# A change to a kernel

A Trainium2 kernel in raw Bass. Each change is traced through the code before it is run; then its result is given, and at the end why.

## The inputs

From the reference program:

~~~python
D_MODEL = 1024
BATCH = 1
SEQ = 1024
DEPTH = 1
DEC_BATCH = 8
DEC_SEQ = 4
PAST_LEN = 8192
PAGE_SIZE = 128
CONV_WIDTH = D_MODEL
CONV_K = 3
GDN_HEADS = 8
GDN_DK = 128
GDN_DV = 128
GDN_CONV_K = 4
GDN_CHUNK = 64
GDN_QK = GDN_HEADS * GDN_DK
GDN_V = GDN_HEADS * GDN_DV
GDN_CONV_CH = 2 * GDN_QK + GDN_V
MEM_TOKENS = 256
MEM_HEADS = 4
MEM_HEAD_DIM = D_MODEL // MEM_HEADS
MEM_Q = MEM_HEADS * MEM_HEAD_DIM
PEER_HEADS = 8
PEER_N_KEYS = 128
PEER_N_EXPERTS = PEER_N_KEYS * PEER_N_KEYS
PEER_D_KEY = 256
PEER_D_HALF = PEER_D_KEY // 2
PEER_TOPK = 16
PEER_BLOCK = 256
N_BRANCHES = 3
EPS = 1e-6
SPLITS = (CONV_WIDTH, CONV_WIDTH, CONV_WIDTH,
          GDN_QK, GDN_QK, GDN_V, GDN_V, GDN_HEADS, GDN_HEADS,
          MEM_Q, N_BRANCHES * D_MODEL)
IN_COLS = 3 * CONV_WIDTH + 2 * GDN_QK + 2 * GDN_V + 2 * GDN_HEADS + MEM_Q + N_BRANCHES * D_MODEL
kernel_name = 'hybrid_conv_gdn_mem_peer_step'
~~~

The reference program's inputs, by name, type and shape:

~~~text
x_prompt: float32 [1, 1024, 1024]
x_sample: float32 [8, 4, 1024]
mem_prompt: float32 [1, 256, 1024]
cache_mem_k: float32 [1, 8, 256, 4, 256]
cache_mem_v: float32 [1, 8, 256, 4, 256]
state_conv: float32 [1, 8, 2, 1024]
state_gdn_conv: float32 [1, 8, 3, 3072]
state_gdn: float32 [1, 8, 8, 128, 128]
norm_mix_g: float32 [1, 1024]
w_in: float32 [1, 1024, 11280]
conv_w: float32 [1, 3, 1024]
gdn_conv_w: float32 [1, 4, 3072]
gdn_a_log: float32 [1, 8]
gdn_dt_bias: float32 [1, 8]
gdn_norm_g: float32 [1, 128]
mem_norm_g: float32 [1, 1024]
w_mem_kv: float32 [1, 1024, 2048]
w_br_conv: float32 [1, 1024, 1024]
w_br_gdn: float32 [1, 1024, 1024]
w_br_mem: float32 [1, 1024, 1024]
w_out: float32 [1, 1024, 1024]
norm_ffn_g: float32 [1, 1024]
peer_w_q: float32 [1, 1024, 2048]
peer_sub_keys: float32 [1, 2, 8, 128, 128]
peer_u: float32 [1, 16384, 1024]
peer_v: float32 [1, 16384, 1024]
final_norm_g: float32 [1024]
~~~

## The kernel

This version passes the check below. Parts that the changes do not touch are left out, as marked.

~~~python
import math
from contextlib import ExitStack
import concourse.bass as bass
from concourse import mybir
P = 128
F32 = mybir.dt.float32
F32R = mybir.dt.float32r
I32 = mybir.dt.int32
U32 = mybir.dt.uint32
ALU = mybir.AluOpType
ACT = mybir.ActivationFunctionType
X = mybir.AxisListType.X
ds = bass.ds
D = 1024
KT = D // P
TP = 1024
NB, TS = 8, 4
NS = NB * TS
N = TP + NS
NCH = 3
CH = N // NCH
NT = 9
CK, GK = 3, 4
H = 8
M = 256
# ... lines 26 to 41 left out
def chunk(c):
    return slice(c * CH, (c + 1) * CH)
class Weights:
    def __init__(self, nc, ctx, name, slots_of=None, side=None):
        def sem(n):
            return nc.alloc_semaphore(f"{name}_{n}")
        if slots_of:
            self.raw, self.high, self.low = slots_of.raw, slots_of.high, slots_of.low
        else:
            self.allocate(nc, ctx, name, side)
        self.landed = [sem("landed0"), sem("landed1")]
        self.high_made = sem("high_made")
        self.low_made = sem("low_made")
        self.product_done = sem("product_done")
        self.passed = sem("passed")
    def allocate(self, nc, ctx, name, side):
        self.raw = ctx.enter_context(nc.sbuf_tensor(name + "_raw", [P, 2, KT, P], F32, side=side))
        self.high = [ctx.enter_context(nc.sbuf_tensor(f"{name}_high{s}", [P, KT, P], F32R, side=side)) for s in range(2)]
        self.low = [ctx.enter_context(nc.sbuf_tensor(f"{name}_low{s}", [P, KT, P], F32R, side=side)) for s in range(2)]
def load_weights(sp, wt, dram, column, w, s, first=False):
# ... lines 62 to 66 left out
def cut_weights(pool, wt, s, turn, w, first=False):
    pool.wait_ge(wt.landed[s], 16 * turn + 16)
    if not first:
        pool.wait_ge(wt.product_done, w - 1)
        pass_waits(pool, wt.passed)
    pool.tensor_copy(wt.high[s][:, :, :], wt.raw[:, s, :, :]).then_inc(wt.high_made, 1)
    pool.wait_ge(wt.high_made, w + 1)
    pool.tensor_tensor(wt.low[s][:, :, :], wt.raw[:, s, :, :], wt.high[s][:, :, :].bitcast(F32),
                       ALU.subtract).then_inc(wt.low_made, 1)
def multiply(pe, wt, high, low, banks, s, rows=P, cut=None, each=None):
    for n in range(NCH):
        for kk in range(KT):
            if cut and n == 0:
                pe.wait_ge(cut[0], cut[1] + kk + 1)
            if each:
                pe.wait_ge(each, KT * n + kk + 1)
            for a, b in ((wt.high[s], high), (wt.high[s], low), (wt.low[s], high)):
                last = pe.matmul(banks[0:rows, n, 0:CH], a[:, kk, 0:rows], b[:, kk, chunk(n)],
                                 start=(kk == 0 and a is wt.high[s] and b is high),
# ... lines 86 to 91 stand in the diff
    def did(self, instruction):
        instruction.then_inc(self.sem, 1)
# ... lines 94 to 102 left out
RING = 6
K_LAG = 2
def start_up(nc, k, io, tmp, xT, high, low, wt, w_ab, w_ab_high, w_ab_low, kT, v_rows, mem_flat):
# ... lines 106 to 112 left out
    with ExitStack() as ctx:
        def sb(name, shape):
            return ctx.enter_context(nc.sbuf_tensor("su_" + name, shape, F32))
# ... lines 116 to 130 left out
        landed = [sem(f"landed{s}") for s in range(RING)]
# ... lines 132 to 136 left out
        mem_normed, normed, high_made, low_made = sem("mem_normed"), sem("normed"), sem("high_made"), sem("low_made")
        product_done, kv_kept, kv_turned, rows_kept, kv_out = (
            sem("product_done"), sem("kv_kept"), sem("kv_turned"), sem("rows_kept"), sem("kv_out"))
# ... lines 140 to 226 left out
        def _(pe):
# ... lines 228 to 234 left out
            def turn(kind, t):
                arrive(kind, t)
                size = P if kind == "mem" else x_size[t]
                for half in range(2):
                    q = 2 * t + half + (0 if kind == "mem" else 2 * MT)
                    bank_free(q)
                    for c in range(4):
                        at = (4 * half + c) * P
                        last = pe.transpose(ps_t[:, q % 3, c * P:c * P + size], slot(kind, t)[0:size, at:at + P],
                                            k["ident"][0:size, 0:size])
                    last.then_inc(turned, 1)
# ... lines 246 to 398 left out
        def _(dve):
# ... lines 400 to 428 left out
            for q in range(2 * MT):
                dve.wait_ge(turned, q + 1)
                t, half = q // 2, q % 2
# ... lines 432 to 477 left out
def project_in(nc, k, io, tmp, high, low, wt, w_ab_high, w_ab_low):
# ... lines 479 to 485 left out
    with ExitStack() as ctx:
        def sb(name, shape, dt=F32):
            return ctx.enter_context(nc.sbuf_tensor(name, shape, dt))
        def sem(name):
            return nc.alloc_semaphore(name)
        ps = ctx.enter_context(nc.psum_tensor("p_in", [P, 2, 4, 512], F32))
# ... lines 492 to 536 left out
        def _(pe):
# ... lines 538 to 561 left out
            def turn_states(q):
                g, half = q // 2, q % 2
# ... lines 564 to 628 left out
        def _(dve):
# ... lines 630 to 713 left out
            for q in range(8):
                g, half = q // 2, q % 2
# ... lines 716 to 718 left out
                at = (max(g - 1, 0) * KT + 4 * half) * P
                dve.tensor_copy(dst[:, at:at + 512], ps[0:rows, q % 2, 3, :]).then_inc(states_kept, 1)
SCALE = (D // MH) ** -0.5
def load_cache(sp, io, cache, cache_in, name, b):
# ... lines 723 to 728 stand in the diff
        self.scalar, self.vector, self.vector_end = scalar, vector, vector_end
        self.soft, self.stored, self.s_summed, self.s_out_kept = soft, stored, s_summed, s_out_kept
def attend(nc, k, io, tmp, kT, v_rows, q, qs, q_in, qs_in, banks, cache, rest):
    tiles = TP // P
    R = MH * TS
    with ExitStack() as ctx:
        def sb(name, shape, dt=F32):
            return ctx.enter_context(nc.sbuf_tensor("at_" + name, shape, dt))
        def sem(name):
            return nc.alloc_semaphore("at_" + name)
        probs = sb("probs", [P, 2, MH, M])
# ... lines 740 to 743 left out
        keysT = sb("keysT", [P, 2, KT, M])
        s_probs = sb("s_probs", [P, M])
# ... lines 746 to 753 left out
        rows_kept, rows_turned = sem("rows_kept"), sem("rows_turned")
        zeroed, padded, s_turned, s_kept_dve, s_kept_act, s_scored, s_summed, s_out_kept, s_stored, soft = (
# ... lines 756 to 771 stand in the diff
            for b in range(2):
                load_cache(sp, io, cache, cache_in, "cache_mem_k", b)
# ... lines 774 to 799 left out
        def tensor(pe):
# ... lines 801 to 809 left out
            def turn(t):
                pe.wait_ge(normed, t + 1)
                if t:
                    pe.wait_ge(kept, t)
                for b in range(MH * MT):
                    last = pe.transpose(probs_turned[:, b, :], probs[:, t % 2, b // MT, (b % MT) * P:(b % MT + 1) * P], k["ident"][:, :])
                last.then_inc(turned, 1)
# ... lines 817 to 970 left out
HG = H // 2
# ... lines 972 to 976 left out
def gates_and_samples(nc, k, io, tmp, high, low, wt, w0, q, qs, q_in, qs_in):
    tiles = 3 * KT
    chunks = tiles * NCH
# ... lines 980 to 983 left out
    with ExitStack() as ctx:
        def sb(name, shape, dt=F32):
            return ctx.enter_context(nc.sbuf_tensor("gs_" + name, shape, dt))
# ... lines 987 to 991 left out
        upto, after = sb("upto", [NS, NS]), sb("after", [NS, NS])
# ... lines 993 to 1010 left out
        ps = ctx.enter_context(nc.psum_tensor("gs_ps", [P, 4, 512], F32))
# ... lines 1012 to 1022 left out
        o_copied, o_part, intra_done, o_made, o_squared, o_rooted, o_inverted, o_normed, o_turned, y_made = (
# ... lines 1024 to 1029 left out
        def wide(b, rows=slice(0, NS)):
# ... lines 1031 to 1092 left out
        def _(pe):
# ... lines 1094 to 1110 left out
            def turn(out, src, n):
                for h in range(HS):
                    last = pe.transpose(out[:, h, :], src[:, h, :], k["ident"][0:n, 0:n])
                return last
# ... lines 1115 to 1275 left out
        def _(dve):
            dve.tensor_tensor(upto[:, :], k["upto"][0:NS, 0:NS], k["same_seq"][:, :], ALU.mult).then_inc(cut, 1)
            dve.tensor_tensor(after[:, :], k["after"][0:NS, 0:NS], k["same_seq"][:, :], ALU.mult).then_inc(cut, 1)
# ... lines 1279 to 1293 left out
            def half(hf):
# ... lines 1295 to 1347 left out
                dve.scalar_tensor_tensor(out=y[:, :, :], in0=small(3, 0, P), scalar=k["gdn_gain"][:, 0:1], in1=of(z, hf),
                                         op0=ALU.mult, op1=ALU.mult).then_inc(y_made, 1)
# ... lines 1350 to 1362 left out
def delta_prompt(nc, k, io, tmp, first, first_in, wt, at, banks8, dead):
    chunks = TP // P
    NL = len(LEVELS)
    HALF = P // 2
# ... lines 1367 to 1369 left out
    with ExitStack() as ctx:
        def sb(name, columns=P):
            return [ctx.enter_context(nc.sbuf_tensor(f"dp_{name}{g}", [P, HG, columns], F32)) for g in range(2)]
        def over_dead(n, name):
            return [nc.alloc_sbuf_tensor_at(f"dp_{name}{g}", [P, HG, P], F32, offset=dead + (2 * n + g) * 4 * HG * P) for g in range(2)]
        def one(name, shape):
            return ctx.enter_context(nc.sbuf_tensor("dp_" + name, shape, F32))
# ... lines 1377 to 1384 left out
        upto_q = one("upto_q", [P, P])
        steps = one("steps", [P, P])
        decays_q = one("decays_q", [P, NT, H])
# ... lines 1388 to 1390 left out
        R = sb("R", HALF)
        v_in = sb("v_in")
        k_out, read, v_new, o_state, o, o_sq = (
            over_dead(n, name) for n, name in enumerate(("k_out", "read", "v_new", "o_state", "o", "o_sq")))
        logs, norms = one("logs", [P, 2, H]), one("norms", [P, 2, H])
        k_length, k_power = one("k_length", [P, H]), one("k_power", [P, H])
# ... lines 1397 to 1403 stand in the diff
        names = ("totalled exp_made masked zeroed upto_made steps_made decays_made squared summed logged o_logged "
                 "norms_made o_inverted shifted g_stepped g_ready scaled o_scaled diffed raised beta_weighed weighted gram attn_done attn_kept "
                 "L_ready hot_made inv_made invT_made r_done r_kept grown invT_ready inv_kept "
                 "back_turned back_kept krow_done krow_kept vrow_done vrow_kept read_done read_kept v_ready v_done v_kept state_done "
                 "intra_done grow_done S_part S_ready o_part o_ready o_squared o_normed o_turned y_ready S_out").split()
        m = {n: sem(n) for n in names}
        block = ctx.enter_context(nc.Block())
        def q_of(g, s):
            return qkv[:, s, 0, g * HG:(g + 1) * HG, :]
        def k_of(g, s):
            return qkv[:, s, 1, g * HG:(g + 1) * HG, :]
        def v_of(g, s):
            return qkv[:, s, 2, g * HG:(g + 1) * HG, :]
        def S_of(g):
            return S[:, g * HG:(g + 1) * HG, :]
        def of_group(x, g):
            return x[:, g * HG:(g + 1) * HG]
        def odd_columns(x, lv):
            return x[:, :, :].rearrange("p h (c e j) -> p h c e j", e=2, j=LEVELS[lv])[:, :, :, 1, :]
        def packed(x, lv):
            return x.rearrange("p h (c j) -> p h c j", j=LEVELS[lv])
# ... lines 1425 to 1437 stand in the diff
                sp.dma_start(qkv[:, s, :, :, :], tmp["qkv"][:, :, ds(t * P, P)].rearrange("p (a h) n -> p a h n", h=H)).then_inc(landed[s], 16)
            def load_z(t, s):
                sp.dma_start(z[:, s, :, :], tmp["z"][:, :, ds(t * P, P)]).then_inc(z_landed[s], 16)
            def store(t):
                for g in range(2):
                    sp.wait_ge(m["y_ready"], 2 * t + g + 1)
                    sp.dma_start(tmp["yb"][:, g * HG:(g + 1) * HG, ds(t * P, P)], y[:, g, :, :]).then_inc(stored[g], 16)
            def turn(t, s):
                sp.wait_ge(m["state_done"], 2 * t + 2)
                load(t + 2, s)
                store(t)
                load_z(t + 2, s)
# ... lines 1450 to 1474 left out
        def _(pe):
# ... lines 1476 to 1479 left out
            def turn(out, src):
                for h in range(HG):
                    last = pe.transpose(out[:, h, :], src[:, h, :], k["ident"][:, :])
                return last
# ... lines 1484 to 1505 left out
            def multiply_keys(t, g, s):
                heads(B(g, 0), k_of(g, s), k_of(g, s)).then_inc(m["gram"], 1)
            def multiply_queries(t, g, s):
                heads(B(g, 1), k_of(g, s), q_of(g, s)).then_inc(m["attn_done"], 1)
# ... lines 1510 to 1519 left out
                heads(grow_bank(g), inv[g], R[g]).then_inc(m["grown"], 1)
            def turn_back(t, g):
# ... lines 1522 to 1530 stand in the diff
                    pe.wait_ge(m["L_ready"], n + 1)
                    if not first:
                        pe.wait_ge(m["S_ready"], n - 1)
                    heads(B(g, 0), k_of(g, s), S_of(g)).then_inc(m["read_done"], 1)
# ... lines 1535 to 1565 left out
                for g in range(2):
# ... lines 1567 to 1572 left out
                    heads(B(g, 1), q_of(g, s), S_of(g)).then_inc(m["state_done"], 1)
# ... lines 1574 to 1577 left out
                for g in range(2):
                    n = 2 * t + g
                    pe.wait_ge(m["v_kept"], n + 1)
                    heads(B(g, 3), k_out[g], v_new[g]).then_inc(m["grow_done"], 1)
                    if not first:
                        pe.wait_ge(m["y_ready"], n - 1)
                    elif not last:
                        pe.wait_ge(m["raised"], n + 3)
                    heads(B(g, 2), attnT[g], v_new[g]).then_inc(m["intra_done"], 1)
                if not last:
                    for g in range(2):
# ... lines 1589 to 1595 stand in the diff
            for b in range(3):
                at.value_sums(pe, b)
            for g in range(2):
# ... lines 1599 to 1617 left out
            chunk_turn(1, 1)
            with pe.Fori(1, chunks // 2 - 1) as i:
                for s in range(2):
# ... lines 1621 to 1629 stand in the diff
                act.activation(sq_q[g][:, :, :], q_of(g, s), ACT.Square)
                act.activation(sq_k[g][:, :, :], k_of(g, s), ACT.Square).then_inc(m["squared"], 1)
            def square_output(t, g, s):
                act.wait_ge(m["o_ready"], 2 * t + g + 1)
                for h in range(HG):
                    at = g * HG + h
# ... lines 1636 to 1675 left out
            def chunk_turn(t, s, next_landed, first=False, last=False, second=False):
# ... lines 1677 to 1696 left out
                for g in range(2):
                    act.wait_ge(m["back_turned"], 2 * t + g + 1)
                    act.copy(inv[g][:, :, :], B(g, 0)).then_inc(m["back_kept"], 1)
                for g in range(2):
                    n = 2 * t + g
                    act.wait_ge(m["v_done"], n + 1)
                    act.copy(v_new[g][:, :, :], B(g, 0)).then_inc(m["v_kept"], 1)
            at.scalar(act)
            act.wait_ge(landed[0], 16)
            for g in range(2):
                square(0, g, 0)
# ... lines 1708 to 1714 stand in the diff
            chunk_turn(0, 0, 16, first=True)
            chunk_turn(1, 1, 32, second=True)
            with act.Fori(1, chunks // 2 - 1) as i:
                for s in range(2):
# ... lines 1719 to 1727 stand in the diff
            invert_output(chunks - 1)
        @block.gpsimd
        def _(pool):
# ... lines 1731 to 1756 left out
                pool.tensor_tensor(weight[g][:, :, :], over_heads(k["after"][:, :]), over_columns(of_group(beta_in, g)),
                                   ALU.mult).then_inc(m["beta_weighed"], 1)
# ... lines 1759 to 1822 left out
            scale_output(chunks - 1, 1)
        @block.vector
        def _(dve):
            def of(name, t, g):
                return k[name][:, ds(t, 1), g * HG:(g + 1) * HG].rearrange("p o h -> p (o h)")
            def decays(n, t, g):
                return k["decays"][:, n:n + 1, ds(t, 1), g * HG:(g + 1) * HG].rearrange("p a o h -> p (a o h)")
            def step_gates(t):
                dve.wait_ge(m["shifted"], t + 1)
                glog = k["glog"][:, ds(t, 1), :].rearrange("p o h -> p (o h)")
                dve.tensor_tensor(g_step[:, :], shifts, glog, ALU.add).then_inc(m["g_stepped"], 1)
# ... lines 1834 to 1845 stand in the diff
                mask = sibling[:, lv, :].unsqueeze(1).broadcast_to([P, HG, HALF])
                dve.tensor_tensor(R[g][:, :, :], R_bank(g), mask, ALU.mult).then_inc(m["r_kept"], 1)
            def extend(t, lv, g):
                dve.wait_ge(m["grown"], level_at(t, lv - 1, g, NL - 1))
                at = odd_columns(invT[g], lv)
                dve.tensor_tensor(at, at, packed(grow_bank(g), lv), ALU.subtract).then_inc(m["invT_ready"], 1)
# ... lines 1852 to 1855 left out
            def keep_k_out(t, g, s):
                dve.wait_ge(m["krow_done"], 2 * t + g + 1)
                dve.tensor_tensor(k_out[g][:, :, :], B(g, 2), over_columns(of_group(out_by[:, s, :], g)), ALU.mult).then_inc(m["krow_kept"], 1)
            def keep_v_in(t, g):
                dve.wait_ge(m["vrow_done"], 2 * t + g + 1)
                dve.tensor_tensor(v_in[g][:, :, :], B(g, 2), over_columns(of("beta", t, g)), ALU.mult).then_inc(m["vrow_kept"], 1)
# ... lines 1862 to 1864 left out
                dve.tensor_tensor(o_state[g][:, :, :], B(g, 1), over_columns(of_group(state_by[:, s, :], g)), ALU.mult).then_inc(m["o_part"], 1)
# ... lines 1866 to 1870 left out
                dve.tensor_tensor(S_of(g), S_of(g), B(g, 3), ALU.add).then_inc(m["S_ready"], 1)
# ... lines 1872 to 1966 left out
            with dve.Fori(1, chunks // 2 - 1) as i:
                for s in range(2):
# ... lines 1969 to 1982 stand in the diff
            pe.wait_ge(cut[0], cut[1] + kk + 1)
        for n in range(NCH):
            for a, b in ((wt.high[s], high), (wt.high[s], low), (wt.low[s], high)):
                last = pe.matmul(banks[:, n, 0:CH], a[:, kk, :], b[:, kk, chunk(n)],
                                 start=(kk == 0 and a is wt.high[s] and b is high),
                                 stop=(kk == KT - 1 and a is wt.low[s]))
        if kk == KT - 1:
            last.then_inc(wt.product_done, 1)
        elif row_done:
            last.then_inc(row_done, 1)
NEXT_MADE = 2
def merge_branches(nc, k, io, tmp, raw, first_in, high, low, wt, wt_next, gain, wide, square_banks):
# ... lines 1995 to 1997 left out
    with ExitStack() as ctx:
        def sb(name, shape, dt=F32):
            return ctx.enter_context(nc.sbuf_tensor("mb_" + name, shape, dt))
        def sem(name):
            return nc.alloc_semaphore("mb_" + name)
        ps = wide
        x2T = sb("x2T", [P, KT, N])
        gate = sb("gate", [P, 2, N])
        part = sb("part", [P, 2, N])
# ... lines 2007 to 2017 left out
        high_made, low_made, row_done, gated, merged_done, last_merged = (
            sem(n) for n in ("high_made", "low_made", "row_done", "gated", "merged_done", "last_merged"))
        first_high, first_low = sem("first_high"), sem("first_low")
# ... lines 2021 to 2031 left out
        def _(sp):
            def next_raw(st, c):
                if st:
                    sp.wait_ge(low_made, KT * (st - 1) + c + 1)
                else:
                    sp.wait_ge(first_low, KT * (NCH - 1) + c + 1)
                src = tmp[stages[st + 1][0]] if st < 2 else tmp["xT"]
                sp.dma_start(raw[:, ds(c, 1), :], src[:, ds(c, 1), :]).then_inc(raw_in, 16)
            for st, (_, name) in enumerate(stages):
# ... lines 2041 to 2046 stand in the diff
                        next_raw(st, 2 * i + u)
            def store(n):
                sp.wait_ge(gated, W0 + KT * (n + 1))
                sp.dma_start(tmp["x2T"][:, :, chunk(n)], x2T[:, :, chunk(n)]).then_inc(x2_out, 16)
            for u in range(units):
# ... lines 2052 to 2054 left out
                else:
                    sp.wait_ge(wt.low_made, w - 2)
# ... lines 2057 to 2059 left out
            for u in range(2):
                sp.wait_ge(wt.low_made, W0 + units - 2 + u)
                load_weights(sp, wt_next, io["peer_w_q"], u * P, u, u, first=True)
            store(NCH - 1)
            sp.wait_ge(x2_out, 16 * NCH)
        @block.gpsimd
        def _(pool):
# ... lines 2067 to 2069 left out
            for u in range(2, units):
                _, _, w = unit(u)
                pool.wait_ge(w_raised, u - 1)
                pool.tensor_tensor(w_low[u % 3][:, :, :], w_raw[u % 3], w_high[u % 3][:, :, :].bitcast(F32),
                                   ALU.subtract).then_inc(wt.low_made, 1)
# ... lines 2075 to 2088 stand in the diff
                with pe.Fori(1, KT // 2 - 1) as i:
                    for s in range(2):
                        w = st * KT + 2 * i + s
                        pe.wait_ge(wt.low_made, w + 1)
                        pe.wait_ge(gated, w - 1)
                        multiply(pe, wt, high, low, ps[:, s, :, :], s)
                for s in range(2):
                    w = st * KT + KT - 2 + s
                    pe.wait_ge(wt.low_made, w + 1)
                    pe.wait_ge(gated, w - 1)
# ... lines 2099 to 2331 left out
DC = 2
CD = ND // DC
SUMMED = G - 1
HEAD_TILES = 4
# ... lines 2336 to 2350 left out
class Acts:
    def __init__(self, nc, ctx, banks):
        def sb(name, shape, dt=F32):
            return ctx.enter_context(nc.sbuf_tensor("ea_" + name, shape, dt))
        def sem(name):
            return nc.alloc_semaphore("ea_" + name)
        self.u_raw = sb("u_raw", [P, 2, D])
        self.uT_high = [sb(f"uT_high{s}", [P, KT, P], F32R) for s in range(2)]
        self.uT_low, self.u_plain = zip(*[rounded(nc, ctx, f"ea_uT_low{s}", [P, KT, P]) for s in range(2)])
        self.coef = sb("coef", [P, 2, ND])
        self.banks = banks
        self.u_in, self.u_passed = [sem("u_in0"), sem("u_in1")], sem("u_passed")
        self.uT_high_made, self.uT_low_made = sem("uT_high_made"), sem("uT_low_made")
        self.chunk_done, self.chunk_kept = sem("chunk_done"), sem("chunk_kept")
        self.stored = [sem("stored0"), sem("stored1")]
class Gathered:
    def __init__(self, nc, ctx, high_plain, low_plain):
        def sb(name, shape, dt=F32):
            return ctx.enter_context(nc.sbuf_tensor("gt_" + name, shape, dt))
        def columns(of, t):
            return of[:, :, t * P:(t + 1) * P]
        self.index = sb("index", [P, G, P], U32)
        self.gate = sb("gate", [P, G, P])
        self.h_row = [columns(high_plain, t) for t in range(G)]
        self.sum_row = [columns(low_plain, t) for t in range(G)]
        self.x2T = low_plain[:, :, 0:GT]
        self.act = high_plain[:, 0:G, SUMMED * P:(SUMMED + 1) * P]
# ... lines 2378 to 2386 left out
def act_chunk(pe, acts, high, low, e, s, n, first=False):
# ... lines 2388 to 2397 left out
def raise_u(act, acts, e, nth, s, first=False):
# ... lines 2399 to 2402 left out
def gelu_chunk(act, acts, tmp, e, nth, s, n, first=False):
# ... lines 2404 to 2414 left out
def top_experts(nc, k, io, tmp, high, low, room, picks, wt, acts, gt, wide):
# ... lines 2416 to 2418 left out
    with ExitStack() as ctx:
# ... lines 2420 to 2423 left out
        prod, ps = wide[:, 0, :, :], wide[:, 1, :, :]
# ... lines 2425 to 2585 left out
        def _(act):
# ... lines 2587 to 2604 left out
            def act_tiles(i, u, first=False):
                half = HEAD_TILES // 2 * i + u
# ... lines 2607 to 2654 left out
        def _(dve):
# ... lines 2656 to 2691 left out
            def select(h, own, between=None, first=False):
                for a0, a1, nb, at0 in ((0, TOP_A, TOPK, 0), (TOP_A, TOPK, TOP_B, WIDE)):
                    one = top[0][:, :, a0:a1].unsqueeze(3).broadcast_to([P, NT, a1 - a0, nb])
                    two = top[1][:, :, 0:nb].unsqueeze(2).broadcast_to([P, NT, a1 - a0, nb])
# ... lines 2696 to 2800 left out
def spread_gates(nc, k, io, tmp, high, low, room, picks, wt, acts, gt):
# ... lines 2802 to 2813 left out
    with ExitStack() as ctx:
# ... lines 2815 to 2825 left out
        ps = ctx.enter_context(nc.psum_tensor("sg_ps", [P, SLOTS, UN, P], F32))
# ... lines 2827 to 2830 left out
        landed = [sem(f"landed{r}") for r in range(RING)]
# ... lines 2832 to 2855 left out
        def _(dve):
# ... lines 2857 to 2862 left out
            def round_of(i, first=False):
# ... lines 2864 to 2867 left out
                for r in range(units):
# ... lines 2869 to 2875 left out
                    if r % (per_chunk * DC) == per_chunk:
                        e, half, s = tile_of(i, r // (per_chunk * DC))
# ... lines 2878 to 2887 left out
        def _(pe):
# ... lines 2889 to 2896 left out
            def round_of(i, first=False):
                for r in range(units):
                    if r % per_chunk == 0:
                        j, n = r // per_chunk // DC, r // per_chunk % DC
                        e, half, s = tile_of(i, j)
# ... lines 2902 to 2907 left out
        def _(act):
# ... lines 2909 to 2912 left out
            def round_of(i, first=False):
                for r in range(units):
                    if r % per_chunk == 0:
                        j, n = r // per_chunk // DC, r // per_chunk % DC
                        e, half, s = tile_of(i, j)
# ... lines 2918 to 2930 left out
        def _(sp):
            sp.dma_start(gt.x2T, tmp["x2T"][:, :, 0:GT]).then_inc(x2_in, 16)
            def store_part(i, bs, q, at):
                sp.wait_ge(kept, at)
                part = slice(q * P // PARTS, (q + 1) * P // PARTS)
# ... lines 2936 to 2954 left out
def experts(nc, k, io, tmp, high, low, yT, acts, wt, gt, gates_stored):
# ... lines 2956 to 2964 left out
    with ExitStack() as ctx:
# ... lines 2966 to 3012 left out
        def _(sp):
# ... lines 3014 to 3033 left out
            def turn(g, last=False):
                if not last:
                    load_live_u(g + 1, 0)
                load_gates(live(g, 0), (s_low_made, 2 * g + 2))
                if not last:
                    load_live_u(g + 1, 1)
                    load_kept(g + 1, 0, 2 * g + 2)
                    load_gates(2 * g + 2, (l_weighed, 2 * g + 2))
                    for s in range(2):
                        load_v(g + 1, s)
                    load_kept(g + 1, 1, 2 * g + 3)
                    for s in range(2):
                        load_live_v(g, s, lv_plain, lv_in, (multiplied, KT * (g + 1)))
# ... lines 3047 to 3092 left out
        def _(pe):
# ... lines 3094 to 3100 left out
            def values(g, first=False):
# ... lines 3102 to 3106 left out
                for c in range(KT):
                    bank = c % 3
# ... lines 3109 to 3147 left out
            def turn(g):
                products(g, 0)
                products(g, 1)
                values(g)
# ... lines 3152 to 3160 left out
        def _(act):
# ... lines 3162 to 3189 left out
            def turn(g, first=False, last=False):
                if not first:
                    for s in range(2):
                        round_live(g - 1, s)
                if first:
                    gelu(g, 0, first)
                for s in range(2):
                    raise_v(g, s)
                if first:
                    for t in range(G):
                        act.wait_ge(x2_turned, t + 1)
                        act.copy(gt.sum_row[t], out_banks[t]).then_inc(sums_here, 1)
                for s in range(2):
                    round_stash(g, s)
                if not first:
                    gelu(g, 0)
                    for s in range(2):
                        raise_live_v(g - 1, s)
                if not last:
                    raise_live_u(g + 1, 0)
                gelu(g, 1, first)
                raise_dots(g)
                if not last:
                    raise_live_u(g + 1, 1)
# ... lines 3214 to 3239 left out
        def _(dve):
# ... lines 3241 to 3293 left out
            def turn(g, first=False, last=False):
# ... lines 3295 to 3406 left out
def build(nc, io):
# ... lines 3408 to 3412 left out
    with ExitStack() as ctx:
        def sb(name, shape, dt=F32):
            return ctx.enter_context(nc.sbuf_tensor(name, shape, dt))
        k = dict(ones=sb("ones", [P, P]), eps=sb("eps", [P, 1]), ident=sb("ident", [P, P]),
                 iota_i=sb("iota_i", [P, P], I32), iota=sb("iota", [P, P]), upto=sb("upto", [P, P]),
                 after=sb("after", [P, P]), same_seq=sb("same_seq", [NS, NS]), chan_a=sb("chan_a", [P, KT, 32]),
                 gdn_gain=sb("gdn_gain", [P, 1]), dt_bias=sb("dt_bias", [P, H]),
# ... lines 3420 to 3422 left out
        with nc.cleanup_on_exit(), ExitStack() as streams:
# ... lines 3424 to 3431 left out
            with nc.cleanup_on_exit(), ExitStack() as part:
                k["chan_g"] = part.enter_context(nc.sbuf_tensor("chan_g", [P, 3 * KT, 32], F32))
                w_ab_high, w_ab_low = (part.enter_context(nc.sbuf_tensor(n, [P, KT, 2 * H], F32R)) for n in ("w_ab_high", "w_ab_low"))
                high = part.enter_context(nc.sbuf_tensor("h_high", [P, KT, N], F32R))
                low = part.enter_context(nc.sbuf_tensor("h_low", [P, KT, N], F32R))
                wt = Weights(nc, part, "w_in")
                with nc.sbuf_tensor("xT", [P, KT, N], F32) as xT, nc.sbuf_tensor("w_ab", [P, KT, 2 * H], F32) as w_ab:
# ... lines 3439 to 3441 left out
                gates_and_samples(nc, k, io, tmp, high, low, wt, BEFORE_GATES, q, qs, q_in, qs_in)
            yT = streams.enter_context(nc.sbuf_tensor("yT", [P, KT, N], F32, side="right"))
# ... lines 3444 to 3466 stand in the diff
                    with nc.sbuf_tensor("picks", [P, 2 * NT * TOPK * TOPK], F32) as picks:
                        top_experts(nc, k, io, tmp, high, low, yT, picks, wt_keys, acts, gt, wide)
                        shared.close()
# ... lines 3470 to 3492 left out
~~~

## The check

Each version is built for the chip and then run in the instruction-level simulator with its race detector on. The run must end, and the outputs must be finite and agree with the reference within bounds. A version can fail by a data race, a semaphore race, a deadlock, NaN or inf, wrong values, a read of memory that it has not written, or a refusal by the build. The simulator fills memory that was never written with NaN and refuses most reads of bytes that still belong to an earlier tile.

## Change 1, to the kernel above

~~~diff
--- before.py
+++ after.py
@@ -86,6 +86,12 @@
                                  stop=(kk == KT - 1 and a is wt.low[s]))
         if n == NCH - 1:
             last.then_inc(wt.product_done, 1)
+def multiply_plain(pe, wt, first, first_in, out, n, kks):
+    for kk in kks:
+        pe.wait_ge(first_in[kk], 16)
+        last = pe.matmul(out, wt.raw[:, 0, kk, :], first[:, kk, chunk(n)], start=(kk == 0), stop=(kk == KT - 1))
+    return last
+EARLY = KT // 2
 class Steps:
     def __init__(self, eng, sem, base=0):
         self.eng, self.sem, self.base, self.n = eng, sem, base, 0
@@ -723,6 +729,13 @@
     sp.dma_start(cache[:, b, :, :], io[name][b].rearrange("(t p) h d -> p t (h d)", p=P)).then_inc(cache_in[b], 16)
 def load_queries(sp, tmp, q, q_in, t):
     sp.dma_start(q[:, t % 2, :, :], tmp["mq"][:, :, t * P:(t + 1) * P]).then_inc(q_in[t % 2], 16)
+class Banks:
+    def __init__(self, two, six):
+        self.two, self.six = two, six
+    def some(self, b, count):
+        return self.two[:, b:b + count, :] if b < 2 else self.six[:, b - 2:b - 2 + count, :]
+    def one(self, b):
+        return self.two[:, b, :] if b < 2 else self.six[:, b - 2, :]
 class Programs:
     def __init__(self, sync, sync_end, gpsimd, tensor, value_sums, tensor_end, scalar, vector, vector_end, soft, stored, s_summed, s_out_kept):
         self.sync, self.sync_end, self.gpsimd, self.tensor, self.value_sums, self.tensor_end = sync, sync_end, gpsimd, tensor, value_sums, tensor_end
@@ -756,16 +769,16 @@
             sem(n) for n in ("zeroed", "padded", "s_turned", "s_kept_dve", "s_kept_act", "s_scored", "s_summed",
                              "s_out_kept", "s_stored", "soft"))
         def scores_of(t):
-            return banks[:, 2 * (t % 2):2 * (t % 2) + 2, :].rearrange("p b (h m) -> p (b h) m", m=M)
-        probs_turned = banks[:, 4:6, :].rearrange("p b (c n) -> p (b c) n", n=P)
-        values_of = banks[:, 6:8, :].rearrange("p b (c n) -> p (b c) n", n=P)
-        s_scores = banks[:, 4, 0:M]
+            return banks.some(2 * (t % 2), 2).rearrange("p b (h m) -> p (b h) m", m=M)
+        probs_turned = banks.some(4, 2).rearrange("p b (c n) -> p (b c) n", n=P)
+        values_of = banks.some(6, 2).rearrange("p b (c n) -> p (b c) n", n=P)
+        s_scores = banks.one(4)[:, 0:M]
         def s_values(half):
-            return banks[:, 4 * half + 3, :]
+            return banks.one(4 * half + 3)
         def s_columns(c):
-            return banks[:, 4 * (c // 4) + 3, (c % 4) * P:(c % 4 + 1) * P]
+            return banks.one(4 * (c // 4) + 3)[:, (c % 4) * P:(c % 4 + 1) * P]
         def keys_bank(g):
-            return banks[:, g % 4, :].rearrange("p (c n) -> p c n", n=P)
+            return banks.one(g % 4).rearrange("p (c n) -> p c n", n=P)
         def keys_half(g):
             return keysT[:, (g // 4) % 2, 4 * (g % 2):4 * (g % 2) + 4, (g // 2 % 2) * P:(g // 2 % 2 + 1) * P]
         def sync(sp):
@@ -1397,7 +1410,6 @@
         g_step, beta_in = one("g_step", [P, H]), one("beta_in", [P, H])
         read_by, out_by, state_by, o_by = (one(n, [P, 2, H]) for n in ("read_by", "out_by", "state_by", "o_by"))
         o_ss, o_log, o_inv, o_r = (one(n, [P, H]) for n in ("o_ss", "o_log", "o_inv", "o_r"))
-        banks = banks8[:, :, :].rearrange("p (g b) (h n) -> p g b h n", g=2, h=HG)
         landed = [sem("landed0"), sem("landed1")]
         z_landed = [sem("z_landed0"), sem("z_landed1")]
         stored = [sem("stored0"), sem("stored1")]
@@ -1425,13 +1437,13 @@
         def level_at(t, lv, g, per):
             return (t * per + lv) * 2 + g + 1
         def B(g, b):
-            return banks[:, g, b, :, :]
+            return banks8.one(4 * g + b).rearrange("p (h n) -> p h n", h=HG)
         def R_bank(g):
-            return banks[:, g, 3, :, 0:HALF]
+            return B(g, 3)[:, :, 0:HALF]
         def grow_bank(g):
-            return banks[:, g, 3, :, HALF:P]
-        wide_sums = [banks[:, a, 1, :, :].rearrange("p h n -> p (h n)").rearrange("p (h n) -> p h n", n=HALF) for a in range(2)]
-        shifts = banks[:, 1, 1, 0, 0:H]
+            return B(g, 3)[:, :, HALF:P]
+        wide_sums = [banks8.one(4 * a + 1).rearrange("p (h n) -> p h n", n=HALF) for a in range(2)]
+        shifts = banks8.one(5)[:, 0:H]
         @block.sync
         def _(sp):
             def load(t, s):
@@ -1522,9 +1534,12 @@
                 pe.wait_ge(m["invT_ready"], level_at(t, TOP - 2, g, NL - 1))
                 pe.wait_ge(m["read_kept"], 2 * t + g + 1)
                 turn(B(g, 0), invT[g]).then_inc(m["back_turned"], 1)
-            def turn_output(n, g):
+            def turn_output(n, g, bank=None):
                 pe.wait_ge(m["o_normed"], n + 1)
-                turn(B(g, 2), o[g]).then_inc(m["o_turned"], 1)
+                turn(B(g, 2) if bank is None else bank, o[g]).then_inc(m["o_turned"], 1)
+            def merge_first(n, kks):
+                pe.wait_ge(wt.landed[0], 16)
+                multiply_plain(pe, wt, first, first_in, banks8.six[:, n, 0:CH], n, kks)
             def chunk_turn(t, s, first=False, last=False):
                 for g in range(2):
                     n = 2 * t + g
@@ -1589,7 +1604,7 @@
                         pe.wait_ge(m["o_part"], 2 * t + g + 1)
                         multiply_queries(t + 1, g, 1 - s)
             at.tensor(pe)
-            totals = banks[:, 0, 0, :, :].rearrange("p h n -> p (h n)")[:, 0:3 * NT * H].rearrange("p (a c) -> p a c", a=3)
+            totals = banks8.one(0)[:, 0:3 * NT * H].rearrange("p (a c) -> p a c", a=3)
             for n, mask in enumerate(("upto", "after", "ones")):
                 last = pe.matmul(totals[:, n, :], k[mask][:, :], k["glog"][:, :, :], start=True, stop=True)
             last.then_inc(m["totalled"], 1)
@@ -1621,9 +1636,15 @@
                     chunk_turn(2 * i + s, s)
             chunk_turn(chunks - 2, 0)
             chunk_turn(chunks - 1, 1, last=True)
+            merge_first(2, range(KT))
+            pe.wait_ge(m["S_ready"], 2 * chunks - 1)
+            merge_first(1, range(EARLY))
             for g in range(2):
                 pe.wait_ge(m["o_ready"], 2 * chunks - 1 + g)
-                turn_output(2 * chunks - 2 + g, g)
+                pe.wait_ge(m["o_part"], 2 * chunks - 1)
+                turn_output(2 * chunks - 2 + g, g, bank=B(0, g))
+            merge_first(1, range(EARLY, KT))
+            merge_first(0, range(EARLY))
         @block.scalar
         def _(act):
             def square(t, g, s):
@@ -1708,7 +1729,7 @@
             take_logs(0)
             make_norms(0, first=True)
             act.wait_ge(m["totalled"], 1)
-            totals = banks[:, 0, 0, :, :].rearrange("p h n -> p (h n)")[:, 0:3 * NT * H].rearrange("p (a t h) -> p a t h", a=3, h=H)
+            totals = banks8.one(0)[:, 0:3 * NT * H].rearrange("p (a t h) -> p a t h", a=3, h=H)
             act.activation(k["decays"][:, :, :, :], totals, ACT.Exp).then_inc(m["exp_made"], 1)
             for g in range(2):
                 raise_decays(0, g, first=True)
@@ -1719,9 +1740,8 @@
                     chunk_turn(2 * i + s, s, 16 * i + 16 + 16 * s)
             chunk_turn(chunks - 2, 0, 16 * (chunks // 2))
             chunk_turn(chunks - 1, 1, None, last=True)
-            for u in range(2):
-                act.wait_ge(wt.landed[u], 16)
-                act.copy(wt.high[u][:, :, :], wt.raw[:, u, :, :]).then_inc(wt.high_made, 1)
+            act.wait_ge(wt.landed[1], 16)
+            act.copy(wt.high[1][:, :, :], wt.raw[:, 1, :, :]).then_inc(wt.high_made, 2)
             for g in range(2):
                 square_output(chunks - 1, g, 1)
             take_output_logs(chunks - 1)
@@ -1834,12 +1854,12 @@
             def norm_output(t, g):
                 dve.wait_ge(m["o_scaled"], t + 1)
                 dve.tensor_tensor(o[g][:, :, :], o[g][:, :, :], over_columns(of_group(o_r, g)), ALU.mult).then_inc(m["o_normed"], 1)
-            def finish_output(t, g, s, z_in, first=False):
+            def finish_output(t, g, s, z_in, first=False, bank=None):
                 dve.wait_ge(m["o_turned"], 2 * t + g + 1)
                 dve.wait_ge(z_landed[s], z_in)
                 if not first:
                     dve.wait_ge(stored[g], 16 * t)
-                dve.scalar_tensor_tensor(out=y[:, g, :, :], in0=B(g, 2), scalar=k["gdn_gain"][:, 0:1],
+                dve.scalar_tensor_tensor(out=y[:, g, :, :], in0=B(g, 2) if bank is None else bank, scalar=k["gdn_gain"][:, 0:1],
                                          in1=z[:, s, g * HG:(g + 1) * HG, :], op0=ALU.mult, op1=ALU.mult).then_inc(m["y_ready"], 1)
             def keep_couple(t, lv, g):
                 dve.wait_ge(m["r_done"], level_at(t, lv - 1, g, NL - 1))
@@ -1969,14 +1989,13 @@
                     chunk_turn(2 * i + s, s, 16 * i + 16 * s)
             chunk_turn(chunks - 2, 0, 16 * (chunks // 2 - 1))
             chunk_turn(chunks - 1, 1, 16 * (chunks // 2), "last")
-            for u in range(2):
-                dve.wait_ge(wt.high_made, u + 1)
-                dve.tensor_tensor(wt.low[u][:, :, :], wt.raw[:, u, :, :], wt.high[u][:, :, :].bitcast(F32),
-                                  ALU.subtract).then_inc(wt.low_made, 1)
+            dve.wait_ge(wt.high_made, 2)
+            dve.tensor_tensor(wt.low[1][:, :, :], wt.raw[:, 1, :, :], wt.high[1][:, :, :].bitcast(F32),
+                              ALU.subtract).then_inc(wt.low_made, 2)
             for g in range(2):
                 norm_output(chunks - 1, g)
             for g in range(2):
-                finish_output(chunks - 1, g, 1, 16 * (chunks // 2))
+                finish_output(chunks - 1, g, 1, 16 * (chunks // 2), bank=B(0, g))
 def multiply_by_rows(pe, wt, high, low, banks, s, cut=None, row_done=None):
     for kk in range(KT):
         if cut:
@@ -2041,6 +2060,7 @@
                 if st == 0:
                     for c in range(2):
                         next_raw(0, c)
+                    sp.wait_ge(wt.product_done, 1)
                 with sp.Fori(1 if st == 0 else 0, KT // 2) as i:
                     for u in range(2):
                         load_weights(sp, wt, io[name], (2 * i + u) * P, st * KT + 2 * i + u, u)
@@ -2075,14 +2095,15 @@
         @block.tensor
         def _(pe):
             def branch(st):
-                for s in range(2):
+                if st == 0:
+                    multiply_plain(pe, wt, raw, first_in, ps[:, 0, 0, 0:CH], 0, range(EARLY, KT)).then_inc(wt.product_done, 1)
+                    pe.wait_ge(wt.low_made, 2)
+                    multiply(pe, wt, high, low, ps[:, 1, :, :], 1, each=first_low)
+                for s in range(2 if st else 0):
                     w = st * KT + s
                     pe.wait_ge(wt.low_made, w + 1)
-                    if st:
-                        pe.wait_ge(gated, w - 1)
-                    if s == 0 and st == 0:
-                        multiply(pe, wt, high, low, ps[:, s, :, :], s, each=first_low)
-                    elif s == 0:
+                    pe.wait_ge(gated, w - 1)
+                    if s == 0:
                         multiply_by_rows(pe, wt, high, low, ps[:, s, :, :], s, cut=(low_made, KT * (st - 1)))
                     else:
                         multiply(pe, wt, high, low, ps[:, s, :, :], s)
@@ -3444,23 +3465,24 @@
             wt_merge = Weights(nc, streams, "w_mb", side="right")
             wt_keys = Weights(nc, streams, "w_tk", slots_of=wt_merge)
             first_in = [nc.alloc_semaphore(f"ya_in{kk}") for kk in range(KT)]
+            banks = streams.enter_context(nc.psum_tensor("ea_banks", [P, DC, 512], F32))
+            shared = ExitStack()
+            wide = shared.enter_context(nc.psum_tensor("wide", [P, 2 * NCH, 512], F32))
+            banks8 = Banks(banks, wide)
             with nc.cleanup_on_exit(), ExitStack() as part:
                 rest = part.enter_context(ExitStack())
                 rest.enter_context(nc.sbuf_tensor("at_cache_rest", [P, MT, D], F32, side="right"))
                 cache = nc.alloc_sbuf_tensor_at("at_cache", [P, NB, MT, D], F32, offset=nc.sbuf_top)
-                banks8 = part.enter_context(nc.psum_tensor("at_banks", [P, 8, 512], F32))
                 at = attend(nc, k, io, tmp, kT, v_rows, q, qs, q_in, qs_in, banks8, cache, rest)
                 for name, shape in (("decays", [P, 3, NT, H]), ("beta_decay", [P, NT, H])):
                     k[name] = part.enter_context(nc.sbuf_tensor(name, shape, F32))
                 delta_prompt(nc, k, io, tmp, yT, first_in, wt_merge, at, banks8, dead)
             memory.close()
             with ExitStack() as late:
-                with nc.cleanup_on_exit(), ExitStack() as part:
+                with ExitStack() as part:
                     high, high_plain = rounded(nc, part, "h2_high", [P, KT, N])
                     low, low_plain = rounded(nc, part, "h2_low", [P, KT, N])
-                    banks = part.enter_context(nc.psum_tensor("ea_banks", [P, DC, 512], F32))
-                    shared = ExitStack()
-                    wide = shared.enter_context(nc.psum_tensor("wide", [P, 2, NCH, 512], F32))
+                    wide = wide[:, :, :].rearrange("p (s n) c -> p s n c", s=2)
                     merge_branches(nc, k, io, tmp, yT, first_in, high, low, wt_merge, wt_keys, gain(FFN), wide, banks)
                     acts = Acts(nc, part, banks)
                     gt = Gathered(nc, part, high_plain, low_plain)
~~~

### Trace

1. The diff, hunk by hunk.
   - `multiply_plain` and `EARLY = 4`: fp32 matmuls of `wt.raw` slot 0 by `first`, behind `first_in[kk]`.
   - `Banks` joins a two-bank and a six-bank PSUM tensor.
   - `attend` views go through `some` and `one`.
   - `delta_prompt`: `B`, `R_bank`, `grow_bank`, `wide_sums`, `shifts` and both `totals` are rebuilt.
   - PE: `turn_output` gains `bank`, and the tail gains `merge_first` calls with waits on `S_ready` and `o_part`.
   - ACT and DVE: the cuts of slot 0 go, and slot 1 increments by 2. `finish_output` gains `bank`.
   - `merge_branches`: SP waits on `product_done`, and PE finishes w = 0 with plain products.
   - `build`: PSUM tensors move outward, and one `cleanup_on_exit` goes.

2. Bank mapping. `two` is [P,2,512], banks 0 and 1. `six` is [P,6,512], banks 2 to 7. `B(g,b)` is `one(4*g+b)`, so B(0,0..3) = 0..3 and B(1,0..3) = 4..7. In `attend`, `some(0,2)` lies in `two`, while `some(2,2)`, `some(4,2)` and `some(6,2)` are `six` 0:2, 2:4 and 4:6. No pair straddles the tensors. `shifts` was banks[1,1], now `one(5)`, the same bank. `totals` keeps 3*9*8 = 216 columns of bank 0. The mapping is unchanged.

3. PSUM space. Two banks plus `2 * NCH` = 6 banks make 8 of 2 KiB, the whole of PSUM. The old `at_banks` with 8 is removed, and the later pair is no longer allocated again. The late view `p (s n) c -> p s n c` gives s = 0 the `six` banks 0..2 and s = 1 the banks 3..5. Thus `ps[:, 0, n]` is the bank that `merge_first(n)` wrote.

4. Does `merge_first(2, range(KT))` overwrite live data? It writes `six` 2, bank 4 = B(1,0). Its last visible producer is the product signalled by `v_done`, and its reader is `act.copy(v_new[g]..., B(g, 0))`, which increments `v_kept`. PE waited `m["v_kept"], n + 1` for n = 15 (chunks = 8) before the last grow product. Bank 4 is free.

5. `merge_first(1, range(EARLY))` writes `six` 1, bank 3 = B(0,3). It holds `heads(B(g, 3), k_out[g], v_new[g])`, read by DVE in the addition that increments `S_ready`. The last group-0 addition is increment 2*7+0+1 = 15, and the wait is 2*8-1 = 15. That covers it, and group 1 reads bank 7. Closed by `pe.wait_ge(m["S_ready"], 2 * chunks - 1)`.

6. The turned outputs go to B(0,0) and B(0,1), banks 0 and 1. Bank 0 was read by the `v_kept` copy for n = 14, already waited. Bank 1 held group 0's state product, read into `o_state` with `o_part`. Its last group-0 increment is 15, equal to the new wait. For g = 1 the same bank-1 reader is covered. `finish_output` reads `B(0, g)` after `o_turned` 15 and 16, so both sides name the same bank. PE writing bank 1 during the DVE read of bank 0 touches different banks.

7. `merge_first(0, range(EARLY))` writes bank 2 = B(0,2), which held group 0's intra product. PE has by then passed `o_ready` 15 and 16 and both `o_normed` waits, so the output was made and normed. Old code rewrote this bank behind the first of each, `o_ready` 15 and the `o_normed` wait for group 0.

8. Do split accumulation groups survive? Bank 3 has kk 0..3, then transposes to banks 0 and 1, then kk 4..7. The Trainium skill's PSUM page limits a `first_mm` clear to the bank and quadrants written, so other banks' starts do not disturb it. Bank 2 has kk 0..3 with start at kk = 0, then kk 4..7 in the next block with stop at kk = 7. The only printed PE writes between go to no bank at all; the merge block begins with this product. Its columns 0:352 fit 512.

9. Operands: `wt.raw[:, 0, kk, :]` is F32 [P,128] and `first[:, kk, chunk(n)]` is F32 [P,352]. Both types match and both are SBUF. Plain fp32 replaces the three-part split, so precision does not suffer.

10. Could PE's new wait on `first_in` close a cycle? `merge_first(2, range(8))` needs all eight loads before the final `turn_output`, hence before the last `y_ready` that SP's `store(7)` waits for. If SP issued any of those loads after that store, it would hang. The issuing lines are left out (1450 to 1474). `wt.landed` was already needed by ACT before `square_output` of the last chunk, so weight loads come before that store; for `first_in` the printed lines do not decide.

11. Cut counts. ACT waits `landed[1]`, cuts slot 1 and adds 2 to `high_made`. DVE waits 2 and adds 2 to `low_made`. Totals leave the block at 2 and 2, as before. PE in merge waits `low_made` 2 before `multiply(..., 1, each=first_low)`. No printed reader uses `high[0]` or `low[0]` for w = 0. The `each` waits run 1 to 24 over n and kk, the same sequence as before for w = 0.

12. Raw slot 0 is now read by PE, whereas `low_made` is already 2. Could the load for w = 2 overwrite it? SP has `sp.wait_ge(wt.product_done, 1)` before the Fori, and that increment sits on the last plain matmul. The tensor page says matmuls complete in program order, so it covers banks 2, 3 and 4 too. w = 1 then raises `product_done` to 2, as the old numbering had.

13. `raw` (yT) is also read by PE at chunk 0, kk 4..7, in the merge block. `next_raw(0, c)` for c = 0, 1 precedes the SP wait, but those kk were read in the earlier block. c = 2..7 come inside the Fori from i = 1, after `product_done` 1. The remaining overwrite is ordered.

14. Gating: `pe.wait_ge(gated, w - 1)` was skipped for st = 0 and the new loop is empty there. For st = 1, s = 0, w = 8 waits 7, as before.

15. Scopes. `wt_merge` and `first_in` are allocated before the delta part, so its cleanup does not own them. The late part loses its own cleanup, yet the outer `nc.cleanup_on_exit()` around `streams` remains. `banks` now lives until `streams` exits; the scope's end (3470 to 3492) is left out.

16. Weighing. The riskiest new accesses are the plain product's reads of `wt.raw` slot 0 and yT in merge, closed by `sp.wait_ge(wt.product_done, 1)`; the bank reuses are closed by `S_ready` 15, `o_part` 15, `v_kept` 16 and `o_ready` 15. The residual risk is a hang through unseen load order, or semaphore and PSUM scopes at the end. No printed line leads to a fault, so the version is expected to pass.

Verdict before the run: it passes the check (chance of passing: 77 in 100).

### Result

The version passed the check. It also gave the right result on a Trainium2 chip.

## Why change 1 passed

A near version read memory that it had not written, or went out of bounds:

~~~text
RuntimeError: Attempt to read data for psum tensor wide (id: 10) accessed memory that's potentially conflicting with
  - at_banks (line 3466, 
~~~

From that version to this one (the hunks that bear on the fault; 5 others are left out):

~~~diff
--- before.py
+++ after.py
@@ -730,4 +730,11 @@
 def load_queries(sp, tmp, q, q_in, t):
     sp.dma_start(q[:, t % 2, :, :], tmp["mq"][:, :, t * P:(t + 1) * P]).then_inc(q_in[t % 2], 16)
+class Banks:
+    def __init__(self, two, six):
+        self.two, self.six = two, six
+    def some(self, b, count):
+        return self.two[:, b:b + count, :] if b < 2 else self.six[:, b - 2:b - 2 + count, :]
+    def one(self, b):
+        return self.two[:, b, :] if b < 2 else self.six[:, b - 2, :]
 class Programs:
     def __init__(self, sync, sync_end, gpsimd, tensor, value_sums, tensor_end, scalar, vector, vector_end, soft, stored, s_summed, s_out_kept):
@@ -1534,5 +1540,5 @@
             def merge_first(n, kks):
                 pe.wait_ge(wt.landed[0], 16)
-                multiply_plain(pe, wt, first, first_in, banks8[:, 2 + n, 0:CH], n, kks)
+                multiply_plain(pe, wt, first, first_in, banks8.six[:, n, 0:CH], n, kks)
             def chunk_turn(t, s, first=False, last=False):
                 for g in range(2):
@@ -3460,9 +3466,12 @@
             wt_keys = Weights(nc, streams, "w_tk", slots_of=wt_merge)
             first_in = [nc.alloc_semaphore(f"ya_in{kk}") for kk in range(KT)]
+            banks = streams.enter_context(nc.psum_tensor("ea_banks", [P, DC, 512], F32))
+            shared = ExitStack()
+            wide = shared.enter_context(nc.psum_tensor("wide", [P, 2 * NCH, 512], F32))
+            banks8 = Banks(banks, wide)
             with nc.cleanup_on_exit(), ExitStack() as part:
                 rest = part.enter_context(ExitStack())
                 rest.enter_context(nc.sbuf_tensor("at_cache_rest", [P, MT, D], F32, side="right"))
                 cache = nc.alloc_sbuf_tensor_at("at_cache", [P, NB, MT, D], F32, offset=nc.sbuf_top)
-                banks8 = part.enter_context(nc.psum_tensor("at_banks", [P, 8, 512], F32))
                 at = attend(nc, k, io, tmp, kT, v_rows, q, qs, q_in, qs_in, banks8, cache, rest)
                 for name, shape in (("decays", [P, 3, NT, H]), ("beta_decay", [P, NT, H])):
@@ -3471,10 +3480,8 @@
             memory.close()
             with ExitStack() as late:
-                with nc.cleanup_on_exit(), ExitStack() as part:
+                with ExitStack() as part:
                     high, high_plain = rounded(nc, part, "h2_high", [P, KT, N])
                     low, low_plain = rounded(nc, part, "h2_low", [P, KT, N])
-                    banks = part.enter_context(nc.psum_tensor("ea_banks", [P, DC, 512], F32))
-                    shared = ExitStack()
-                    wide = shared.enter_context(nc.psum_tensor("wide", [P, 2, NCH, 512], F32))
+                    wide = wide[:, :, :].rearrange("p (s n) c -> p s n c", s=2)
                     merge_branches(nc, k, io, tmp, yT, first_in, high, low, wt_merge, wt_keys, gain(FFN), wide, banks)
                     acts = Acts(nc, part, banks)
~~~

The place where this could most easily break is the product for w = 0, whose partial sums stay in PSUM across two phases. `merge_first` finishes chunks 2 and 1 and starts chunk 0 with kk 0 to 3. The merge phase then adds only kk 4 to 7 of chunk 0, through `ps[:, 0, 0, 0:CH]`, and relies on the other two banks as they stand.

The near version wrote `banks8[:, 2 + n, 0:CH]` in `at_banks`, which ended with its `part` scope, and then allocated `ea_banks` and a new `wide`. Its message says that a read of `wide` met bytes of `at_banks`. The reader is not named; likely it is the first continuing matmul of chunk 0 or the later read of chunks 1 and 2.

Here `wide` is allocated once, before both phases. `merge_first` writes `banks8.six[:, n, 0:CH]`, and `wide[:, :, :].rearrange("p (s n) c -> p s n c", s=2)` is only a view, so s = 0 covers six-banks 0 to 2. The deciding rule comes from the message: in the simulator, for most reads, bytes read through a tensor must not still belong to an earlier one. No chip run of the near version is shown.

The trace in hindsight. Step 3 decided it: the old eight-bank tensor goes, the later pair is not allocated again, and `ps[:, 0, n]` is what `merge_first(n)` wrote. Step 8 followed the split accumulation. Neither stated the ownership rule, and step 16 ranked `wt.raw` and yT first instead of the sums carried across the phases. Recounted: the chunk width is 1056 / 3 = 352, and `S_ready` and `o_part` wait for 15. Step 10 rested on left-out load lines and step 15 on the left-out scope end; the pass settles both doubts for the simulator, and the chip run gave the right result.

To carry over. When a change carries partial sums in PSUM from one phase into the next, check that both phases use one tensor allocated outside both, not merely the same bank numbers.
